# Norm gain moved from the input-projection weights to the activations, with the opening schedule, the Strassen operand sums and the weight-unit slots rearranged

A Trainium2 kernel in Tile, reviewed for correctness before it was run.

## The reference

~~~python
import jax, jax.numpy as jnp
from jax import lax
import numpy as np
D_MODEL = 1024
BATCH = 1
SEQ = 1024
DEPTH = 1
DEC_BATCH = 8
DEC_SEQ = 4
PAST_LEN = 8192
PAGE_SIZE = 128
D_MIX = D_MODEL
D_CONV = D_MIX // 2
CONV_HEADS = 8
D_POOL = D_MIX - D_CONV
POOL_WINDOWS = (2, 4, 8, 16)
N_POOL_GROUPS = len(POOL_WINDOWS)
POOL_GC = D_POOL // N_POOL_GROUPS
POOL_MAX = max(POOL_WINDOWS)
CONV_W = 3
D_IN = 4 * D_CONV + 2 * D_POOL
EPS = 1e-6
kernel_name = "hymba_conv_pool_decoder_step"
def _rmsnorm(x, g):
    xf = x.astype(jnp.float32)
    r = lax.rsqrt(jnp.mean(xf * xf, axis=-1, keepdims=True) + EPS)
    return (xf * r).astype(x.dtype) * g
def _mixer(h, conv_buf, pool_buf, n_past, w_in, conv_w, pool_w, pool_scale, w_out):
    bsz, s, _ = h.shape
    proj = jnp.einsum('bsd,de->bse', h, w_in)
    b_g, c_g, u, z_a, v, z_b = jnp.split(
        proj, [D_CONV, 2 * D_CONV, 3 * D_CONV, 4 * D_CONV, 4 * D_CONV + D_POOL], axis=-1)
    cu = c_g * u
    up = jnp.concatenate([conv_buf.astype(cu.dtype), cu], axis=1)
    yc = conv_w[0] * up[:, 0:s]
    for k in range(1, CONV_W):
        yc = yc + conv_w[k] * up[:, k:k + s]
    y_a = b_g * yc * jax.nn.silu(z_a)
    new_conv = up[:, -(CONV_W - 1):]
    vp = jnp.concatenate([pool_buf.astype(v.dtype), v], axis=1)
    vpf = vp.astype(jnp.float32)
    cs = jnp.concatenate([jnp.zeros((bsz, 1, D_POOL), jnp.float32),
                          jnp.cumsum(vpf, axis=1)], axis=1)
    cs_end = cs[:, POOL_MAX:POOL_MAX + s]
    pos = n_past + jnp.arange(s, dtype=jnp.int32) + 1
    means = []
    for gi, w in enumerate(POOL_WINDOWS):
        sl = slice(gi * POOL_GC, (gi + 1) * POOL_GC)
        wsum = cs_end[..., sl] - cs[:, POOL_MAX - w:POOL_MAX - w + s, sl]
        cnt = jnp.minimum(pos, w).astype(jnp.float32)[None, :, None]
        means.append(wsum / cnt)
    mean = jnp.concatenate(means, axis=-1)
    pooled = (mean - v.astype(jnp.float32)).astype(v.dtype)
    pooled = pooled.reshape(bsz, s, N_POOL_GROUPS, POOL_GC)
    pooled = jnp.einsum('bsgc,gcd->bsgd', pooled, pool_w).reshape(bsz, s, D_POOL)
    y_b = pooled * pool_scale * jax.nn.silu(z_b)
    new_pool = vp[:, -(POOL_MAX - 1):]
    y = jnp.einsum('bse,ed->bsd', jnp.concatenate([y_a, y_b], axis=-1), w_out)
    return y, new_conv, new_pool
def setup_inputs(seed: int = 0) -> dict:
    key = jax.random.key(seed)
    ks = jax.random.split(key, 12)
    f32 = jnp.float32
    x_prompt = jax.random.normal(ks[0], (BATCH, SEQ, D_MODEL), f32)
    x_sample = jax.random.normal(ks[1], (DEC_BATCH, DEC_SEQ, D_MODEL), f32)
    state_conv = jax.random.normal(ks[2], (DEPTH, DEC_BATCH, CONV_W - 1, D_CONV), f32)
    state_pool = jax.random.normal(ks[3], (DEPTH, DEC_BATCH, POOL_MAX - 1, D_POOL), f32)
    norm_g = 1.0 + 0.02 * jax.random.normal(ks[4], (DEPTH, D_MODEL), f32)
    w_in = jax.random.normal(ks[5], (DEPTH, D_MODEL, D_IN), f32) * D_MODEL ** -0.5
    conv_w = jax.random.normal(ks[6], (DEPTH, CONV_W, D_CONV), f32) * CONV_W ** -0.5
    pool_w = jax.random.normal(ks[7], (DEPTH, N_POOL_GROUPS, POOL_GC, POOL_GC), f32) * POOL_GC ** -0.5
    pool_scale = 1.0 + 0.02 * jax.random.normal(ks[8], (DEPTH, D_POOL), f32)
    w_out = jax.random.normal(ks[9], (DEPTH, D_MIX, D_MODEL), f32) * D_MIX ** -0.5
    final_g = 1.0 + 0.02 * jax.random.normal(ks[10], (D_MODEL,), f32)
    return {"x_prompt": x_prompt, "x_sample": x_sample,
            "state_conv": state_conv, "state_pool": state_pool,
            "norm_g": norm_g, "w_in": w_in, "conv_w": conv_w, "pool_w": pool_w,
            "pool_scale": pool_scale, "w_out": w_out, "final_g": final_g}
def reference(x_prompt, x_sample, state_conv, state_pool, norm_g, w_in, conv_w, pool_w,
              pool_scale, w_out, final_g):
    hp, hs = x_prompt, x_sample
    zero_conv = jnp.zeros((BATCH, CONV_W - 1, D_CONV), x_prompt.dtype)
    zero_pool = jnp.zeros((BATCH, POOL_MAX - 1, D_POOL), x_prompt.dtype)
    conv_p, pool_p, conv_s, pool_s = [], [], [], []
    for l in range(DEPTH):
        yp, ncp, npp = _mixer(_rmsnorm(hp, norm_g[l]), zero_conv, zero_pool, 0,
                              w_in[l], conv_w[l], pool_w[l], pool_scale[l], w_out[l])
        ys, ncs, nps = _mixer(_rmsnorm(hs, norm_g[l]), state_conv[l], state_pool[l], PAST_LEN,
                              w_in[l], conv_w[l], pool_w[l], pool_scale[l], w_out[l])
        hp = hp + yp
        hs = hs + ys
        conv_p.append(ncp); pool_p.append(npp); conv_s.append(ncs); pool_s.append(nps)
    y_prompt = _rmsnorm(hp, final_g)
    y_sample = _rmsnorm(hs, final_g)
    new_state_conv_p = jnp.stack(conv_p, axis=0)
    new_state_pool_p = jnp.stack(pool_p, axis=0)
    new_state_conv_s = jnp.stack(conv_s, axis=0)
    new_state_pool_s = jnp.stack(pool_s, axis=0)
    return (y_prompt, y_sample, new_state_conv_p, new_state_pool_p, new_state_conv_s, new_state_pool_s)
_drawn_inputs = setup_inputs
def setup_inputs(seed=0):
    import zlib
    import numpy as np
    out = dict(_drawn_inputs(seed))
    spreads = {}
    factors = {}
    for name, (base, spread) in spreads.items():
        noise = np.random.default_rng([zlib.crc32(name.encode()), seed]).standard_normal(out[name].shape)
        drawn = base * np.exp(spread * noise) if base else spread * noise
        out[name] = __import__('jax').numpy.asarray(drawn.astype(out[name].dtype))
    for name, factor in factors.items():
        out[name] = (out[name] * factor).astype(out[name].dtype)
    return out
~~~

## The kernel before

This version passed the check below.

~~~python
from contextlib import ExitStack
import concourse.bass as bass
import concourse.tile as tile
from concourse import mybir
from concourse._compat import with_exitstack
F32 = mybir.dt.float32
F32R = mybir.dt.float32r
AF = mybir.ActivationFunctionType
ALU = mybir.AluOpType
ET = mybir.EngineType
P = 128
D = 1024
KD = D // P
KH = KD // 2
SEQ = 1024
NB, NS = 8, 4
NSAMP = NB * NS
TOK = SEQ + NSAMP
NT = 3
TN = TOK // NT
NG = 4
NJ = 4
TAPS = 3
PM = 16
NWARM = 10
EPS = 1e-6
PAIRS = [(("v", 0), ("zb", 0)), (("c", 0), ("u", 0)), (("za", 0), ("b", 0)),
         (("v", 3), ("zb", 3)), (("c", 1), ("u", 1)), (("za", 1), ("b", 1)),
         (("v", 2), ("zb", 2)), (("c", 2), ("u", 2)), (("za", 2), ("b", 2)),
         (("v", 1), ("zb", 1)), (("c", 3), ("u", 3)), (("za", 3), ("b", 3))]
NP = len(PAIRS)
M_ORDER = [t for pair in PAIRS for t in pair]
NF = 2
M_BASE = {"b": 0, "c": 512, "u": 1024, "za": 1536, "v": 2048, "zb": 2560}
E_ORDER = [0, 4, 7, 1, 6, 2, 5, 3]
WF = NF * P + 1
NTT = 5
T0 = NTT * P
TC = TOK - T0
NTOK = (TOK + P - 1) // P
C_CW = 0
C_PS = C_CW + TAPS * NJ
C_CNT = C_PS + NG
C_FG = C_CNT + PM
C_ALL = C_FG + KD
@with_exitstack
def trunk(ctx, tc, xt, xres, xct, w_first, w_in, w_out, pool_w, par, fg, sconv, spool,
          yt, yc_out, nconv_p, npool_p, nconv_s, npool_s):
    nc = tc.nc
    cst = ctx.enter_context(tc.tile_pool(name="cst", bufs=1))
    xp = ctx.enter_context(tc.tile_pool(name="xp", bufs=1))
    wp = ctx.enter_context(tc.tile_pool(name="wp", bufs=1))
    tp = ctx.enter_context(tc.tile_pool(name="tp", bufs=9))
    sp = ctx.enter_context(tc.tile_pool(name="sp", bufs=3))
    sm = ctx.enter_context(tc.tile_pool(name="sm", bufs=2))
    ps = ctx.enter_context(tc.tile_pool(name="ps", bufs=8, space=bass.MemoryType.PSUM))
    cols = [slice(n * TN, (n + 1) * TN) for n in range(NT)]
    both = slice(0, 2 * TN)
    MUL, ADD = ALU.mult, ALU.add
    vt = nc.vector.tensor_tensor
    def tmp(name, dtype=F32):
        return tp.tile([P, TOK], dtype, tag="tmp", name=name)
    def snap(name):
        return sp.tile([P, TN], F32, tag="snap", name=name)
    def bank(name):
        return ps.tile([P, 512], F32, tag="ps", name=name)
    def xtile(tag, name):
        return xp.tile([P, 2, KH, TN], F32R, tag=tag, name=name)
    wz = nc.const_aps.tensor(1.0, [P, 512], mybir.dt.bfloat16)
    pw = bank("warm")
    for _ in range(NWARM):
        nc.tensor.matmul(pw, wz[:, 0:P], wz, start=True, stop=True)
    raw = {2: xp.tile([P, KD, TN], F32, tag="xa", name="raw_2"),
           1: xp.tile([P, KD, TN], F32, tag="xc", name="raw_1"),
           0: xp.tile([P, KD, TN], F32, tag="xd", name="raw_0")}
    wfraw = wp.tile([P, KD, WF], F32, tag="wraw", name="wfraw")
    def load_x(n, k, m):
        nc.sync.dma_start(raw[n][:, k:k + m, :], xt[:, n * KD + k:n * KD + k + m, :])
    for k, m in ((0, 1), (1, 1), (2, 1), (3, 1), (4, 2), (6, 2)):
        nc.sync.dma_start(wfraw[:, k:k + m, :], w_first[:, k:k + m, :])
        load_x(2, k, m)
    for n in (0, 1):
        for k in (0, 4):
            load_x(n, k, 4)
    wraw = {}
    def load_w(p):
        t = wp.tile([P, 4, KH * P], F32, tag="wraw", name=f"wraw_{p}")
        nc.sync.dma_start(t, w_in[:, 2 * p - 2:2 * p].rearrange("p t (h k) c -> p (t h) (k c)", h=2))
        wraw[p] = t
    eps = cst.tile([P, 1], F32, name="eps")
    nc.vector.memset(eps, EPS)
    warm = cst.tile([P, 1], F32, name="warm")
    nc.scalar.activation(warm[:, 0:1], eps, AF.Sqrt)
    ones = tmp("ones")[:, :P]
    nc.vector.memset(ones, 1.0)
    one = cst.tile([P, 1], F32, name="one")
    nc.vector.memset(one, 1.0)
    onesr = cst.tile([P, P], F32R, name="onesr")
    nc.vector.tensor_copy(onesr, ones)
    ident = sm.tile([P, 19 * NB], F32, tag="swin", name="ident")[:, :P]
    nc.gpsimd.memset(ident, 0.0)
    nc.gpsimd.affine_select(out=ident, in_=ident, compare_op=ALU.not_equal, fill=1.0, base=0,
                            pattern=[[-1, P]], channel_multiplier=1)
    ss = cst.tile([P, NTOK], F32, name="ss")
    nc.vector.memset(ss, 1.0)
    part = cst.tile([P, C_ALL], F32, name="part")
    scb = cst.tile([P, NJ, 6 * NB], F32, name="scb")
    spb = cst.tile([P, NG, 19 * NB], F32, name="spb")
    vb = cst.tile([P, PM + TOK], F32, name="vb")
    nc.vector.memset(vb[:, 0:PM], 0.0)
    up = cst.tile([P, 2 + TOK], F32, name="up")
    nc.vector.memset(up[:, 0:2], 0.0)
    ncp = cst.tile([P, NJ, 2], F32, name="ncp")
    npp = cst.tile([P, NG, PM - 1], F32, name="npp")
    R = cst.tile([P, TOK], F32, name="R")
    R2 = cst.tile([P, TOK], F32, name="R2")
    gain = cst.tile([P, KD], F32, name="gain")
    def split2(hi, lo, src):
        nc.scalar.activation(hi, src, AF.Copy)
        nc.vector.tensor_tensor(lo, src, hi.bitcast(F32), op=ALU.subtract)
    def split(dst, src):
        split2(dst[:, 0], dst[:, 1], src)
    A11, A12, A22 = xtile("xe", "A11"), xtile("xf", "A12"), xtile("xg", "A22")
    A21 = xtile("xb", "A21")
    pl = [xtile("xh", "pl_0"), xtile("xi", "pl_1")]
    blocks = {(0, 0): A11, (0, 1): A12, (1, 0): A21, (1, 1): A22, (2, 0): pl[0], (2, 1): pl[1]}
    def split_x(n, k, m):
        dst = blocks[n, k // KH]
        ks = slice(k % KH, k % KH + m)
        split2(dst[:, 0, ks], dst[:, 1, ks], raw[n][:, k:k + m])
    w0 = [wp.tile([P, 2, KH, 2 * P], F32R, tag="wt", bufs=5, name=f"w0_{h}") for h in range(2)]
    def prep_w0(k):
        t, q = w0[k // KH], k % KH
        src, g = wfraw[:, k, :2 * P], wfraw[:, k, 2 * P:]
        nc.scalar.activation(t[:, 0, q], src, AF.Copy, scale=g)
        nc.vector.scalar_tensor_tensor(t[:, 1, q], src, g, t[:, 0, q].bitcast(F32),
                                       op0=ALU.mult, op1=ALU.subtract)
    pm = {}
    def project_first(n, k):
        if k == 0:
            for i in range(2):
                pm[i, n] = bank(f"pm_{i}_{n}")[:, :TN]
        for s, (a, b) in enumerate(((0, 0), (1, 0), (0, 1))):
            for i in range(2):
                nc.tensor.matmul(pm[i, n], w0[k // KH][:, a, k % KH, i * P:(i + 1) * P],
                                 blocks[n, k // KH][:, b, k % KH],
                                 start=k == 0 and s == 0, stop=k == KD - 1 and s == 2)
    unit = {}
    tw = {}
    def gain_w(p):
        for k in range(KD):
            t = wraw[p][:, 0::2] if k < KH else wraw[p][:, 1::2]
            t = t[:, :, k % KH * P:(k % KH + 1) * P]
            nc.scalar.activation(t, t, AF.Copy, scale=gain[:, k:k + 1])
    def make_t(p):
        w = wraw[p]
        t = wp.tile([P, 4, KH * P], F32, tag="tw", name=f"tw_{p}")
        nc.vector.tensor_tensor(t[:, 0:2], w[:, 2:4], w[:, 0::2], op=ALU.subtract)
        nc.vector.tensor_tensor(t[:, 2], w[:, 3], t[:, 0], op=ALU.subtract)
        nc.vector.tensor_tensor(t[:, 3], w[:, 1], t[:, 2], op=ALU.subtract)
        tw[p] = t
    def make_unit(p, u):
        t = wp.tile([P, 2, 2, KH * P], F32R, tag="wt", bufs=5, name=f"w{u}_{p}")
        src = {"a": wraw, "b": wraw, "c": tw, "d": tw}[u][p][:, 0:2 if u in "ac" else 4][:, -2:]
        split(t, src)
        unit[p, u] = t
    WHERE = {"B21": ("a", 1), "B11": ("a", 0), "B12": ("b", 0), "B22": ("b", 1),
             "T1": ("c", 0), "T3": ("c", 1), "T2": ("d", 0), "T4": ("d", 1)}
    def block(pt, p, w, x, first, last):
        u, i = WHERE[w]
        t = unit[p, u]
        seq = [(k, a, b) for k in range(KH) for a, b in ((0, 1), (1, 0))]
        seq += [(k, 0, 0) for k in range(KH)]
        for s, (k, a, b) in enumerate(seq):
            nc.tensor.matmul(pt, t[:, a, i, k * P:(k + 1) * P], x[:, b, k],
                             start=first and s == 0, stop=last and s == len(seq) - 1,
                             skip_group_check=True)
    def load_rows(t, xk):
        nc.sync.dma_start(xk, xres[t * P:(t + 1) * P])
        return xk
    def square_rows(t, xk):
        nc.scalar.activation(xk, xk, AF.Square, accum_out=ss[:, t:t + 1])
    REST = 2 * TN - T0
    def squares_head(acc):
        sh = tmp("sq_h")[:, :KD * REST].rearrange("p (k c) -> p k c", k=KD)
        nc.scalar.activation(sh, raw[1][:, :, TN - REST:], AF.Square)
        return sh
    def sums_head(acc, sh):
        vt(sh[:, :4], sh[:, :4], sh[:, 4:], op=ADD)
        vt(sh[:, :2], sh[:, :2], sh[:, 2:4], op=ADD)
        vt(acc[:, :REST], sh[:, 0], sh[:, 1], op=ADD)
    def squares_last():
        sq = []
        for k in range(0, KD, 3):
            t = tmp(f"sq_{k}").rearrange("p (k c) -> p k c", c=TN)[:, :min(3, KD - k)]
            nc.scalar.activation(t, raw[2][:, k:min(k + 3, KD)], AF.Square)
            sq.append(t)
        return sq
    def sums_last(acc, sq):
        out = acc[:, REST:TC]
        vt(sq[0], sq[0], sq[1], op=ADD)
        vt(sq[0][:, :2], sq[0][:, :2], sq[2], op=ADD)
        yield
        vt(out, sq[0][:, 0], sq[0][:, 1], op=ADD)
        vt(out, out, sq[0][:, 2], op=ADD)
    def sums_rest(acc):
        pt = bank("rest")
        for t in range(NTT, NTOK):
            m = min(P, TOK - t * P)
            i = t - NTT
            nc.tensor.matmul(pt[:m, i:i + 1], acc[:, i * P:i * P + m], one, start=True, stop=True)
        nc.scalar.copy(ss[:, NTT:NTOK - 1], pt[:, :NTOK - 1 - NTT])
        nc.scalar.copy(ss[:NSAMP, NTOK - 1:], pt[:NSAMP, NTOK - 1 - NTT:NTOK - NTT])
    def rows():
        mru = sm.tile([P, 3, NTOK], F32, tag="mru", bufs=1, name="mru")
        ms, r, u = mru[:, 0], mru[:, 1], mru[:, 2]
        nc.vector.tensor_scalar(ms, ss, 1.0 / D, EPS, op0=ALU.mult, op1=ALU.add)
        nc.scalar.activation(u, ms, AF.Sqrt)
        nc.vector.reciprocal(r, u)
        nc.vector.tensor_tensor(u, ms, r, op=ALU.mult)
        nc.vector.tensor_tensor(u, u, r, op=ALU.mult)
        nc.vector.tensor_scalar(u, u, -0.5, 1.5, op0=ALU.mult, op1=ALU.add)
        nc.vector.tensor_tensor(r, r, u, op=ALU.mult)
        rh = sm.tile([P, NTOK], F32R, tag="rh", bufs=1, name="rh")
        nc.scalar.activation(rh, r, AF.Copy)
        vt(u, r, rh.bitcast(F32), op=ALU.subtract)
        dh, dl = (tp.tile([P, TOK], F32R, tag="tmp", name=f"diag_{a}") for a in range(2))
        for t in range(NTOK):
            m = min(P, TOK - t * P)
            nc.scalar.activation(dh[:, t * P:t * P + m], ident[:, :m], AF.Copy, scale=rh[:, t:t + 1].bitcast(F32))
            nc.vector.tensor_scalar(dl[:, t * P:t * P + m], ident[:, :m], u[:, t:t + 1], None, op0=ALU.mult)
        return dh, dl
    def rows_out(diag):
        for n in range(NT):
            pt = bank(f"pr_{n}")[:, :TN]
            for a in (1, 0):
                nc.tensor.matmul(pt, onesr, diag[a][:, cols[n]], start=a == 1, stop=a == 0)
            nc.scalar.copy(R[:, cols[n]], pt)
        nc.scalar.activation(R2, R, AF.Square)
    def sums_row(sums, name):
        w = sums.shape[1]
        pt = bank(f"pr_{name}")[:, :w]
        two = [tp.tile([P, TOK], F32R, tag="tmp", name=f"two_{a}_{name}")[:, :w] for a in range(2)]
        split2(two[0], two[1], sums)
        for a in (1, 0):
            nc.tensor.matmul(pt, onesr, two[a], start=a == 1, stop=a == 0)
        return pt
    def rows_rsqrt(out, pt, name):
        t = tp.tile([P, 512], F32, tag="tmp", name=f"rt_{name}")[:, :pt.shape[1]]
        nc.scalar.activation(t, pt, AF.Sqrt, scale=1.0 / D, bias=eps[:, 0:1])
        nc.vector.reciprocal(out, t)
        nc.vector.scalar_tensor_tensor(t, pt, D * EPS, out, op0=ALU.add, op1=ALU.mult)
        nc.vector.tensor_tensor(t, t, out, op=ALU.mult)
        nc.vector.tensor_scalar(t, t, -0.5 / D, 1.5, op0=ALU.mult, op1=ALU.add)
        nc.vector.tensor_tensor(out, out, t, op=ALU.mult)
    def silu(z):
        nc.scalar.activation(z, z, AF.Silu)
    done = []
    spill = []
    def finish_mix(m, name):
        done.append(m)
        if len(done) < KD:
            d = tc.dram_tile([P, TOK], F32, name=f"spill_{name}")
            nc.sync.dma_start(d, m)
            spill.append(d)
    pooled = {}
    szb = {}
    pws = cst.tile([P, 2, NG, P], F32R, name="pws")
    def after_v(g):
        w = 2 << g
        nc.scalar.copy(spb[:, g, 15 * NB:], vb[:, PM + SEQ:])
        nc.scalar.copy(npp[:, g, :], vb[:, PM + SEQ - 15:PM + SEQ])
        a, sa = vb, spb[:, g, :]
        bufs = [tmp(f"win_{g}_{z}") for z in range(min(g + 1, 2))]
        sbufs = [sm.tile([P, 19 * NB], F32, tag="swin", name=f"swin_{g}_{z}") for z in range(min(g + 1, 2))]
        st = 0
        for l in range(g + 1):
            s = 1 << l
            lo2 = 2 * s
            o, so = bufs[l % 2], sbufs[l % 2]
            nc.vector.tensor_tensor(o[:, lo2:PM + SEQ], a[:, lo2:PM + SEQ], a[:, lo2 - s:PM + SEQ - s], op=ALU.add)
            st += s
            nc.vector.tensor_tensor(so[:, st * NB:], sa[:, st * NB:], sa[:, (st - s) * NB:(19 - s) * NB], op=ALU.add)
            a, sa = o, so
        pt = tmp(f"pl_{g}")
        nc.vector.scalar_tensor_tensor(pt[:, 0:SEQ], a[:, PM:PM + SEQ], 1.0 / w, vb[:, PM:PM + SEQ],
                                       op0=ALU.mult, op1=ALU.subtract)
        nc.vector.scalar_tensor_tensor(pt[:, SEQ:], sa[:, 15 * NB:], 1.0 / w, spb[:, g, 15 * NB:],
                                       op0=ALU.mult, op1=ALU.subtract)
        e = w - 1
        ft = sm.tile([P, PM], F32, tag="first", bufs=1, name=f"first_{g}")
        nc.vector.tensor_tensor(ft[:, :e], a[:, PM:PM + e], part[:, C_CNT:C_CNT + e], op=ALU.mult)
        nc.vector.tensor_tensor(pt[:, 0:e], ft[:, :e], vb[:, PM:PM + e], op=ALU.subtract)
        two = [tmp(f"pooled_{g}_{a}", F32R) for a in range(2)]
        split2(two[0], two[1], pt)
        pooled[g] = two
    def pool_linear(g):
        m = tmp(f"yb_{g}")
        for n in range(NT):
            pt = bank(f"pp_{g}_{n}")
            for s, (a, b) in enumerate(((0, 1), (1, 0), (0, 0))):
                nc.tensor.matmul(pt[:, :TN], pws[:, a, g, :], pooled[g][b][:, cols[n]],
                                 start=(s == 0), stop=(s == 2))
            nc.vector.scalar_tensor_tensor(m[:, cols[n]], pt[:, :TN], part[:, C_PS + g:C_PS + g + 1],
                                           szb[g][:, cols[n]], op0=ALU.mult, op1=ALU.mult)
        finish_mix(m, f"b_{g}")
    keep = {}
    def after_u(j):
        nc.scalar.copy(scb[:, j, 2 * NB:], up[:, 2 + SEQ:])
        nc.scalar.copy(ncp[:, j, :], up[:, SEQ:SEQ + 2])
        yc = tmp(f"yc_{j}")
        cw = [part[:, C_CW + 4 * t + j:C_CW + 4 * t + j + 1] for t in range(TAPS)]
        nc.scalar.activation(yc[:, :SEQ], up[:, 0:SEQ], AF.Copy, scale=cw[0])
        nc.scalar.activation(yc[:, SEQ:], scb[:, j, 0:NSAMP], AF.Copy, scale=cw[0])
        for t in (1, 2):
            nc.vector.scalar_tensor_tensor(yc[:, :SEQ], up[:, t:t + SEQ], cw[t], yc[:, :SEQ],
                                           op0=ALU.mult, op1=ALU.add)
            nc.vector.scalar_tensor_tensor(yc[:, SEQ:], scb[:, j, t * NB:t * NB + NSAMP], cw[t],
                                           yc[:, SEQ:], op0=ALU.mult, op1=ALU.add)
        vt(yc, yc, R, op=MUL)
        keep["yc"] = yc
    def strassen(p, S1, S2, S3, S4, hooks):
        (q, j), (_, _) = PAIRS[p]
        if q == "v":
            left = vb[:, PM:]
            right = szb[j] = tmp(f"szb_{j}")
            scale = R
        elif q == "c":
            left, right = tmp(f"t_{j}"), tmp(f"um_{j}")
            scale = R2
        else:
            left, right = tmp(f"z_{j}"), tmp(f"y_{j}")
            scale = R
        n0, n1, n2 = cols
        def plain(i, name):
            pt = bank(name)[:, :TN]
            block(pt, p, ("B11", "B12")[i], pl[0], True, False)
            block(pt, p, ("B21", "B22")[i], pl[1], False, True)
            return pt
        a = bank(f"a_{p}")[:, :TN]
        s1 = snap(f"s1_{p}")
        block(a, p, "B11", A11, True, False)
        nc.scalar.copy(s1, a)
        b = bank(f"b_{p}")[:, :TN]
        block(b, p, "T2", S2, True, False)
        t1 = snap(f"t1_{p}")
        vt(t1, b, s1, op=ADD)
        c = bank(f"c_{p}")[:, :TN]
        block(c, p, "T1", S1, True, False)
        hooks.get("rest", lambda: None)()
        pL = plain(0, f"l_{p}")
        hooks.get("rows", lambda: None)()
        vt(left[:, n2], pL, scale[:, n2], op=MUL)
        block(a, p, "B21", A12, False, True)
        vt(left[:, n0], a, scale[:, n0], op=MUL)
        block(b, p, "T3", S3, False, False)
        t2 = snap(f"t2_{p}")
        vt(t2, b, s1, op=ADD)
        vt(right[:, n1], c, t2, op=ADD)
        hooks["early"]()
        pR = plain(1, f"r_{p}")
        if q == "v":
            vt(right[:, n2], pR, R[:, n2], op=MUL)
        elif q == "c":
            vt(up[:, 2 + 2 * TN:], pR, left[:, n2], op=MUL)
        else:
            nc.scalar.copy(right[:, n2], pR)
        hooks["middle"]()
        block(b, p, "T4", A22, False, True)
        vt(left[:, n1], b, s1, op=ADD)
        vt(left[:, n1], left[:, n1], scale[:, n1], op=MUL)
        block(c, p, "B22", S4, False, True)
        vt(right[:, n0], c, t1, op=ADD)
        hooks["late"]()
        if q == "v":
            after_v(j)
            vt(right[:, both], right[:, both], R[:, both], op=MUL)
            silu(right)
        elif q == "c":
            vt(up[:, 2:2 + 2 * TN], right[:, both], left[:, both], op=MUL)
            after_u(j)
        else:
            silu(left)
            vt(left, left, keep["yc"], op=MUL)
            vt(right, right, left, op=MUL)
            finish_mix(right, f"a_{j}")
    szb[0] = tmp("szb_0")
    heads = [vb[:, PM:], szb[0]]
    n0, n1, n2 = cols
    with tc.manual_schedule(engines={ET.PE, ET.Activation, ET.DVE, ET.Pool}):
        for k in range(KD):
            prep_w0(k)
            split_x(2, k, 1)
            project_first(2, k)
        nc.vector.tensor_copy(gain.rearrange("p (k o) -> p k o", o=1), wfraw[:, :, 2 * P:])
        load_w(1)
        nc.sync.dma_start(part, par)
        xk = [load_rows(t, q[:, :D]) for t, q in enumerate((R, R2, up[:, 2:]))]
        acc = tmp("acc")
        for n in (0, 1):
            for k in range(0, KD, 2):
                split_x(n, k, 2)
            for k in range(KD):
                project_first(n, k)
        sh = squares_head(acc)
        S1f, S3f, S2f = raw[1][:, KH:], raw[1][:, :KH], raw[0][:, :KH]
        vt(S1f, raw[1][:, :KH], raw[1][:, KH:], op=ADD)
        vt(S3f, raw[0][:, :KH], raw[1][:, :KH], op=ALU.subtract)
        gain_w(1)
        make_unit(1, "a")
        for i in range(2):
            nc.scalar.copy(heads[i][:, n2], pm[i, 2])
        sq = squares_last()
        vt(S2f, S1f, raw[0][:, :KH], op=ALU.subtract)
        make_t(1)
        make_unit(1, "b")
        load_w(2)
        S4f = [tp.tile([P, 2, TN], F32, tag="tmp", name=f"S4f_{h}") for h in range(2)]
        for h in range(2):
            vt(S4f[h], raw[0][:, KH + 2 * h:KH + 2 * h + 2], S2f[:, 2 * h:2 * h + 2], op=ALU.subtract)
        S1 = xtile("xa", "S1")
        split(S1, S1f)
        make_unit(1, "c")
        S3 = xtile("xb", "S3")
        split(S3, S3f)
        x34 = wp.tile([P, 2, D], F32, tag="wt", bufs=5, name="x34")
        xk += [load_rows(t, x34[:, t - 3]) for t in (3, 4)]
        for t in range(3):
            square_rows(t, xk[t])
        for n in (0, 1):
            for i in range(2):
                nc.scalar.copy(heads[i][:, cols[n]], pm[i, n])
        t_0, um = tmp("t_0"), tmp("um_0")
        def plain1(i):
            pt = bank(f"lr{i}_1")[:, :TN]
            block(pt, 1, ("B11", "B12")[i], pl[0], True, False)
            block(pt, 1, ("B21", "B22")[i], pl[1], False, True)
            return pt
        pL = plain1(0)
        pa, pb, pc = (bank(f"{q}_1")[:, :TN] for q in "abc")
        s1, t1, t2 = (snap(f"{q}_1") for q in ("s1", "t1", "t2"))
        block(pa, 1, "B11", A11, True, False)
        nc.scalar.copy(s1, pa)
        pR = plain1(1)
        block(pa, 1, "B21", A12, False, True)
        S2 = xtile("xc", "S2")
        split(S2, S2f)
        make_unit(1, "d")
        S4 = xtile("xd", "S4")
        for h in range(2):
            ks = slice(2 * h, 2 * h + 2)
            split2(S4[:, 0, ks], S4[:, 1, ks], S4f[h])
        nc.scalar.copy(t_0[:, n2], pL)
        block(pb, 1, "T2", S2, True, False)
        vt(t1, pb, s1, op=ADD)
        block(pc, 1, "T1", S1, True, False)
        sums = sums_last(acc, sq)
        gain_w(2)
        make_unit(2, "a")
        nc.scalar.copy(t_0[:, n0], pa)
        next(sums)
        block(pb, 1, "T3", S3, False, False)
        vt(t2, pb, s1, op=ADD)
        vt(um[:, n1], pc, t2, op=ADD)
        make_t(2)
        for t in (3, 4):
            square_rows(t, xk[t])
        vt(up[:, 2 + 2 * TN:], pR, t_0[:, n2], op=MUL)
        make_unit(2, "d")
        block(pb, 1, "T4", A22, False, True)
        vt(t_0[:, n1], pb, s1, op=ADD)
        block(pc, 1, "B22", S4, False, True)
        vt(um[:, n0], pc, t1, op=ADD)
        make_unit(2, "c")
        sums_head(acc, sh)
        for _ in sums:
            pass
        make_unit(2, "b")
        vt(up[:, 2:2 + 2 * TN], um[:, both], t_0[:, both], op=MUL)
    diag = []
    nc.sync.dma_start(scb[:, :, 0:2 * NB], sconv)
    nc.sync.dma_start(spb[:, :, 0:15 * NB], spool)
    def scale_heads():
        vt(up[:, 2:], up[:, 2:], R2, op=MUL)
        after_u(0)
        vt(vb[:, PM:], vb[:, PM:], R, op=MUL)
        vt(szb[0], szb[0], R, op=MUL)
        silu(szb[0])
        pwraw = tmp("pwraw")[:, :NG * P].rearrange("p (g c) -> p g c", c=P)
        nc.sync.dma_start(pwraw, pool_w)
        split(pws, pwraw)
        after_v(0)
    def rest():
        sums_rest(acc)
        diag.extend(rows())
    def rows_2():
        rows_out(diag)
    def pair(p):
        nxt = p + 1 < NP
        def early():
            if nxt:
                load_w(p + 1)
                gain_w(p + 1)
                make_t(p + 1)
                make_unit(p + 1, "a")
        def middle():
            if nxt:
                make_unit(p + 1, "d")
                make_unit(p + 1, "c")
        def late():
            if nxt:
                make_unit(p + 1, "b")
            if p == 2:
                scale_heads()
        hooks = {"early": early, "middle": middle, "late": late}
        if p == 2:
            hooks.update(rest=rest, rows=rows_2)
        strassen(p, S1, S2, S3, S4, hooks)
        if p == 3:
            pool_linear(0)
        if PAIRS[p - 1][0][0] == "v":
            pool_linear(PAIRS[p - 1][0][1])
    with tc.manual_schedule(engines={ET.PE}):
        for p in range(2, NP):
            pair(p)
    nc.sync.dma_start(npool_p, npp)
    nc.sync.dma_start(npool_s, spb[:, :, 4 * NB:])
    nc.sync.dma_start(nconv_p, ncp)
    nc.sync.dma_start(nconv_s, scb[:, :, 4 * NB:])
    wo, mix = {}, {}
    fgt = vb[:, :D]
    nc.sync.dma_start(fgt, fg.partition_broadcast(P))
    WO_TAG = [(wp, "wraw", 1), (wp, "tw", 1), (wp, "wt", 5), (wp, "wt", 5), (wp, "wt", 5),
              (wp, "wt", 5), (wp, "wt", 5), (xp, "xd", 1)]
    MIX_TAG = ["xe", "xc", "xa", "xf", "xb", "xh", "xi", "xg"]
    for k in range(KD):
        pool, tag, bufs = WO_TAG[k]
        wr = tp.tile([P, D], F32, tag="tmp", name=f"woraw_{k}")
        nc.sync.dma_start(wr, w_out[:, k])
        wo[k] = pool.tile([P, 2, D], F32R, tag=tag, bufs=bufs, name=f"wo_{k}")
        split(wo[k], wr)
        if k < KD - 1:
            mr = tmp(f"mixraw_{k}")
            nc.sync.dma_start(mr, spill[k])
        else:
            mr = done[k]
        mix[k] = xp.tile([P, 2, TOK], F32R, tag=MIX_TAG[k], name=f"mix_{k}")
        split(mix[k], mr)
    PASSES = ((1, 0), (0, 1), (0, 0))
    zt = {}
    def load_zt(t):
        zt[t] = tp.tile([P, D], F32, tag="tmp", name=f"zt_{t}")
        nc.sync.dma_start(zt[t], xres[t * P:(t + 1) * P])
    def pieces(t):
        cut = (0, 512, 768, 1024) if t == NTT - 1 else (0, 512, 1024)
        return [(slice(a, b), bank(f"po_{t}_{a}")[:, :b - a]) for a, b in zip(cut, cut[1:])]
    def out_mm(c, pt, t, k):
        for s, (a, b) in enumerate(PASSES):
            nc.tensor.matmul(pt, mix[k][:, b, t * P:(t + 1) * P], wo[k][:, a, c],
                             start=(k == 0 and s == 0), stop=(k == KD - 1 and s == 2))
    def out_tail(t, pcs):
        z = zt[t]
        last = t == NTT - 1
        ss = sm.tile([P, 3], F32, tag="ss", name=f"ss_{t}")
        for i, (c, pt) in enumerate(pcs):
            nc.vector.tensor_tensor(z[:, c], pt, z[:, c], op=ALU.add)
            nc.scalar.activation(pt, z[:, c], AF.Square, accum_out=ss[:, i:i + 1])
        rest = sm.tile([P, 2], F32, tag="rest", name=f"rest_{t}")
        if len(pcs) == 3:
            nc.vector.tensor_tensor(rest[:, 1:2], ss[:, 0:1], ss[:, 1:2], op=ALU.add)
        head = rest[:, 1:2] if len(pcs) == 3 else ss[:, 0:1]
        nc.vector.tensor_scalar(rest[:, 0:1], head, 1.0 / D, EPS, op0=ALU.mult, op1=ALU.add)
        nc.vector.tensor_scalar(rest[:, 1:2], rest[:, 0:1], -0.5, None, op0=ALU.mult)
        if last:
            for c, _ in pcs[:-1]:
                nc.vector.tensor_tensor(z[:, c], z[:, c], fgt[:, c], op=ALU.mult)
            G, H = 384, pcs[-1][0].start
            zg = tp.tile([P, D - H], F32, tag="tmp", name="zg")
            nc.gpsimd.tensor_tensor(zg, z[:, H:], fgt[:, H:], op=ALU.mult)
        i = len(pcs) - 1
        four = sm.tile([P, 4], F32, tag="four", name=f"four_{t}")
        s1, h, r, u = (four[:, q:q + 1] for q in range(4))
        nc.scalar.activation(s1, ss[:, i:i + 1], AF.Sqrt, scale=1.0 / D, bias=rest[:, 0:1])
        nc.vector.scalar_tensor_tensor(h, ss[:, i:i + 1], -0.5 / D, rest[:, 1:2], op0=ALU.mult, op1=ALU.add)
        nc.vector.reciprocal(r, s1)
        nc.vector.tensor_scalar(u, r, r[:, 0:1], h[:, 0:1], op0=ALU.mult, op1=ALU.mult)
        nc.vector.scalar_tensor_tensor(r, u, 1.5, r, op0=ALU.add, op1=ALU.mult)
        rows = slice(t * P, (t + 1) * P)
        if last:
            nc.vector.tensor_scalar(z[:, :G], z[:, :G], r[:, 0:1], None, op0=ALU.mult)
            nc.scalar.activation(z[:, G:H], z[:, G:H], AF.Copy, scale=r[:, 0:1])
            nc.vector.tensor_scalar(z[:, H:], zg, r[:, 0:1], None, op0=ALU.mult)
            nc.sync.dma_start(yt[rows, :G], z[:, :G])
            nc.scalar.dma_start(yt[rows, G:], z[:, G:])
        else:
            nc.vector.scalar_tensor_tensor(z, z, r[:, 0:1], fgt, op0=ALU.mult, op1=ALU.mult)
            nc.sync.dma_start(yt[rows], z)
    zc = {}
    def load_zc(d):
        t = tp.tile([P, 2, TC], F32, tag="tmp", name=f"zc_{d}")
        nc.sync.dma_start(t, xct[:, d:d + 2, :])
        for q in range(2):
            zc[d + q] = t[:, q, :]
        zc[d, 2] = t
    first = [0, 1, 2]
    for t in first:
        load_zt(t)
    pcs = {t: pieces(t) for t in first}
    for k in range(KD):
        for t in first:
            for c, pt in pcs[t]:
                out_mm(c, pt, t, k)
    for t in first:
        out_tail(t, pcs[t])
    for d in range(0, KD, 2):
        load_zc(d)
    accc = R2[:, :TC]
    for d in range(KD):
        pt = bank(f"pc_{d}")[:, :TC]
        for k in range(KD):
            for s, (a, b) in enumerate(PASSES):
                nc.tensor.matmul(pt, wo[k][:, a, d * P:(d + 1) * P], mix[k][:, b, T0:],
                                 start=(k == 0 and s == 0), stop=(k == KD - 1 and s == 2))
        nc.vector.tensor_tensor(zc[d], pt, zc[d], op=ALU.add)
        if d == 0:
            nc.scalar.activation(accc, zc[d], AF.Square)
        else:
            nc.scalar.activation(pt, zc[d], AF.Square)
            nc.vector.tensor_tensor(accc, pt, accc, op=ALU.add)
    def chan_tail():
        rc = R[:, :TC]
        rows_rsqrt(rc, sums_row(accc, "c"), "c")
        for d0, m in ((0, 2), (2, 2), (4, 2), (6, 2)):
            for d in range(d0, d0 + m):
                nc.vector.scalar_tensor_tensor(zc[d], zc[d], part[:, C_FG + d:C_FG + d + 1], rc,
                                               op0=ALU.mult, op1=ALU.mult)
            nc.sync.dma_start(yc_out[:, d0:d0 + m, :], zc[d0, m])
    for t in range(len(first), NTT):
        load_zt(t)
    for t in range(len(first), NTT):
        p2 = pieces(t)
        for i, (c, pt) in enumerate(p2):
            for k in range(KD):
                out_mm(c, pt, t, k)
            if t == len(first) and i == 0:
                chan_tail()
        out_tail(t, p2)
_INS = [
    ("xt", (P, NT * KD, TN)), ("xres", (T0, D)), ("xct", (P, KD, TC)), ("w_first", (P, KD, WF)),
    ("w_in", (P, len(M_ORDER) - NF, KD, P)),
    ("w_out", (P, KD, D)), ("pool_w", (P, NG, P)), ("par", (P, C_ALL)), ("fg", (D,)),
    ("sconv", (P, NJ, 2 * NB)), ("spool", (P, NG, 15 * NB)),
]
_OUTS = [
    ("yt", (T0, D)), ("yc", (P, KD, TC)), ("nconv_p", (P, NJ, 2)), ("npool_p", (P, NG, PM - 1)),
    ("nconv_s", (P, NJ, 2 * NB)), ("npool_s", (P, NG, 15 * NB)),
]
def _lay_out(x_prompt, x_sample, state_conv, state_pool, norm_g, w_in, conv_w, pool_w,
             pool_scale, w_out, final_g):
    import numpy as np
    f = lambda a: np.asarray(a, dtype=np.float32)
    x = np.concatenate([f(x_prompt)[0], f(x_sample).transpose(1, 0, 2).reshape(NSAMP, D)], axis=0)
    xt = x.reshape(NT, TN, KD, P).transpose(3, 0, 2, 1).reshape(P, NT * KD, TN)
    xct = x[T0:].reshape(TC, KD, P).transpose(2, 1, 0)
    w = f(w_in)[0]
    wi = np.stack([
        w[:, M_BASE[q] + i * P:M_BASE[q] + (i + 1) * P].reshape(KD, P, P).transpose(1, 0, 2)
        for q, i in M_ORDER], axis=1)
    wf = np.concatenate([wi[:, :NF].transpose(0, 2, 1, 3).reshape(P, KD, NF * P),
                         f(norm_g)[0].reshape(KD, P).T[:, :, None]], axis=2)
    wo = f(w_out)[0].reshape(KD, P, D)[E_ORDER].transpose(1, 0, 2)
    par = np.concatenate([
        f(conv_w)[0].reshape(TAPS * NJ, P).T,
        f(pool_scale)[0].reshape(NG, P).T,
        np.broadcast_to((1.0 / np.arange(1, PM + 1)).astype(np.float32), (P, PM)),
        f(final_g).reshape(KD, P).T,
    ], axis=1)
    sc = f(state_conv)[0].reshape(NB, 2, NJ, P).transpose(3, 2, 1, 0).reshape(P, NJ, 2 * NB)
    sp = f(state_pool)[0].reshape(NB, 15, NG, P).transpose(3, 2, 1, 0).reshape(P, NG, 15 * NB)
    arrays = dict(xt=xt, xres=x[:T0], xct=xct, w_first=wf, w_in=wi[:, NF:], w_out=wo,
                  pool_w=f(pool_w)[0].transpose(1, 0, 2), par=par, fg=f(final_g), sconv=sc, spool=sp)
    return {f"in_{n}_dram": np.ascontiguousarray(arrays[n]) for n, _ in _INS}
def _give_back(r):
    import numpy as np
    yt, yc, ncp, npp, ncs, nps = (np.asarray(r[f"out_{n}_dram"]) for n, _ in _OUTS)
    c = np.ascontiguousarray
    y = np.concatenate([yt, yc.transpose(2, 1, 0).reshape(TC, D)], axis=0)
    return (
        c(y[:SEQ].reshape(1, SEQ, D)),
        c(y[SEQ:].reshape(NS, NB, D).transpose(1, 0, 2)),
        c(ncp.transpose(2, 1, 0).reshape(1, 1, 2, NJ * P)),
        c(npp.transpose(2, 1, 0).reshape(1, 1, 15, NG * P)),
        c(ncs.reshape(P, NJ, 2, NB).transpose(3, 2, 1, 0).reshape(1, NB, 2, NJ * P)),
        c(nps.reshape(P, NG, 15, NB).transpose(3, 2, 1, 0).reshape(1, NB, 15, NG * P)),
    )
def kernel(**inputs):
    import concourse.bacc as _bacc
    from concourse.bass_utils import run_bass_kernel_spmd as _run
    arrays = _lay_out(**inputs)
    nc = _bacc.Bacc("TRN2", target_bir_lowering=False, num_devices=1, dynamic_dma_scratch_size=1024)
    args = [nc.dram_tensor(f"in_{n}_dram", s, F32, kind="ExternalInput").ap() for n, s in _INS]
    args += [nc.dram_tensor(f"out_{n}_dram", s, F32, kind="ExternalOutput").ap() for n, s in _OUTS]
    with tile.TileContext(nc) as tc:
        trunk(tc, *args)
    r = _run(nc, [arrays], core_ids=[0])
    return _give_back(r.results[0])
~~~

## The change

The norm gain is now applied once to the activations while they are split into high and low float32r parts, so the per-pair `gain_w` pass over eleven weight pairs goes away. The sums S1 to S4 are rebuilt from the raw activations, with the gain fused into `scalar_tensor_tensor` for S1, S2 and S4, using S2 = A22 − S3 and S1 = A11 + S2. The opening loads and projects token blocks 2 and 0 together, which gives the tensor engine more work per arriving chunk. The five rotating weight buffers become five named tags, with a `slot` map that puts each new unit in the buffer whose old unit retires first.

~~~diff
--- before.py
+++ after.py
@@ -55,9 +55,10 @@
     sm = ctx.enter_context(tc.tile_pool(name="sm", bufs=2))
     ps = ctx.enter_context(tc.tile_pool(name="ps", bufs=8, space=bass.MemoryType.PSUM))
     cols = [slice(n * TN, (n + 1) * TN) for n in range(NT)]
     both = slice(0, 2 * TN)
-    MUL, ADD = ALU.mult, ALU.add
+    MUL, ADD, SUB = ALU.mult, ALU.add, ALU.subtract
+    n0, n1, n2 = cols
     vt = nc.vector.tensor_tensor
     def tmp(name, dtype=F32):
         return tp.tile([P, TOK], dtype, tag="tmp", name=name)
     def snap(name):
@@ -75,14 +76,15 @@
            0: xp.tile([P, KD, TN], F32, tag="xd", name="raw_0")}
     wfraw = wp.tile([P, KD, WF], F32, tag="wraw", name="wfraw")
     def load_x(n, k, m):
         nc.sync.dma_start(raw[n][:, k:k + m, :], xt[:, n * KD + k:n * KD + k + m, :])
-    for k, m in ((0, 1), (1, 1), (2, 1), (3, 1), (4, 2), (6, 2)):
+    GROUPS = ((0, 1), (1, 2), (3, 2), (5, 3))
+    for k, m in GROUPS:
         nc.sync.dma_start(wfraw[:, k:k + m, :], w_first[:, k:k + m, :])
-        load_x(2, k, m)
-    for n in (0, 1):
-        for k in (0, 4):
-            load_x(n, k, 4)
+        for n in (2, 0):
+            load_x(n, k, m)
+    for k in (0, 4):
+        load_x(1, k, 4)
     wraw = {}
     def load_w(p):
         t = wp.tile([P, 4, KH * P], F32, tag="wraw", name=f"wraw_{p}")
         nc.sync.dma_start(t, w_in[:, 2 * p - 2:2 * p].rearrange("p t (h k) c -> p (t h) (k c)", h=2))
@@ -123,19 +125,22 @@
     A11, A12, A22 = xtile("xe", "A11"), xtile("xf", "A12"), xtile("xg", "A22")
     A21 = xtile("xb", "A21")
     pl = [xtile("xh", "pl_0"), xtile("xi", "pl_1")]
     blocks = {(0, 0): A11, (0, 1): A12, (1, 0): A21, (1, 1): A22, (2, 0): pl[0], (2, 1): pl[1]}
-    def split_x(n, k, m):
-        dst = blocks[n, k // KH]
-        ks = slice(k % KH, k % KH + m)
-        split2(dst[:, 0, ks], dst[:, 1, ks], raw[n][:, k:k + m])
-    w0 = [wp.tile([P, 2, KH, 2 * P], F32R, tag="wt", bufs=5, name=f"w0_{h}") for h in range(2)]
-    def prep_w0(k):
-        t, q = w0[k // KH], k % KH
-        src, g = wfraw[:, k, :2 * P], wfraw[:, k, 2 * P:]
-        nc.scalar.activation(t[:, 0, q], src, AF.Copy, scale=g)
-        nc.vector.scalar_tensor_tensor(t[:, 1, q], src, g, t[:, 0, q].bitcast(F32),
-                                       op0=ALU.mult, op1=ALU.subtract)
+    def split_x(n, k, g):
+        dst, src = blocks[n, k // KH], raw[n][:, k]
+        hi, lo = (dst[:, a, k % KH] for a in range(2))
+        nc.scalar.activation(hi, src, AF.Copy, scale=g)
+        nc.vector.scalar_tensor_tensor(lo, src, g, hi.bitcast(F32), op0=MUL, op1=SUB)
+    def wtile(i, shape, name, dtype=F32R):
+        return wp.tile(shape, dtype, tag=f"wt{i}", name=name)
+    w0 = [wtile(h, [P, 2, KH, 2 * P], f"w0_{h}") for h in range(2)]
+    def prep_w0(k0, m):
+        for h in range(2):
+            a, b = max(k0, h * KH), min(k0 + m, (h + 1) * KH)
+            if a < b:
+                q = slice(a - h * KH, b - h * KH)
+                split2(w0[h][:, 0, q], w0[h][:, 1, q], wfraw[:, a:b, :2 * P])
     pm = {}
     def project_first(n, k):
         if k == 0:
             for i in range(2):
@@ -145,23 +150,25 @@
                 nc.tensor.matmul(pm[i, n], w0[k // KH][:, a, k % KH, i * P:(i + 1) * P],
                                  blocks[n, k // KH][:, b, k % KH],
                                  start=k == 0 and s == 0, stop=k == KD - 1 and s == 2)
     unit = {}
+    slot = {}
     tw = {}
-    def gain_w(p):
-        for k in range(KD):
-            t = wraw[p][:, 0::2] if k < KH else wraw[p][:, 1::2]
-            t = t[:, :, k % KH * P:(k % KH + 1) * P]
-            nc.scalar.activation(t, t, AF.Copy, scale=gain[:, k:k + 1])
-    def make_t(p):
+    def make_t(p, steps=(0, 1)):
         w = wraw[p]
-        t = wp.tile([P, 4, KH * P], F32, tag="tw", name=f"tw_{p}")
-        nc.vector.tensor_tensor(t[:, 0:2], w[:, 2:4], w[:, 0::2], op=ALU.subtract)
-        nc.vector.tensor_tensor(t[:, 2], w[:, 3], t[:, 0], op=ALU.subtract)
-        nc.vector.tensor_tensor(t[:, 3], w[:, 1], t[:, 2], op=ALU.subtract)
-        tw[p] = t
+        if 0 in steps:
+            tw[p] = wp.tile([P, 4, KH * P], F32, tag="tw", name=f"tw_{p}")
+        t = tw[p]
+        if 0 in steps:
+            vt(t[:, 0:2], w[:, 2:4], w[:, 0::2], op=SUB)
+        if 1 in steps:
+            vt(t[:, 2], w[:, 3], t[:, 0], op=SUB)
+            vt(t[:, 3], w[:, 1], t[:, 2], op=SUB)
     def make_unit(p, u):
-        t = wp.tile([P, 2, 2, KH * P], F32R, tag="wt", bufs=5, name=f"w{u}_{p}")
+        if p not in slot:
+            q = slot[p - 1]
+            slot[p] = {"a": q["spare"], "d": q["a"], "c": q["c"], "b": q["d"], "spare": q["b"]}
+        t = wtile(slot[p][u], [P, 2, 2, KH * P], f"w{u}_{p}")
         src = {"a": wraw, "b": wraw, "c": tw, "d": tw}[u][p][:, 0:2 if u in "ac" else 4][:, -2:]
         split(t, src)
         unit[p, u] = t
     WHERE = {"B21": ("a", 1), "B11": ("a", 0), "B12": ("b", 0), "B22": ("b", 1),
@@ -330,9 +337,8 @@
             scale = R2
         else:
             left, right = tmp(f"z_{j}"), tmp(f"y_{j}")
             scale = R
-        n0, n1, n2 = cols
         def plain(i, name):
             pt = bank(name)[:, :TN]
             block(pt, p, ("B11", "B12")[i], pl[0], True, False)
             block(pt, p, ("B21", "B22")[i], pl[1], False, True)
@@ -385,53 +391,53 @@
             vt(right, right, left, op=MUL)
             finish_mix(right, f"a_{j}")
     szb[0] = tmp("szb_0")
     heads = [vb[:, PM:], szb[0]]
-    n0, n1, n2 = cols
     with tc.manual_schedule(engines={ET.PE, ET.Activation, ET.DVE, ET.Pool}):
-        for k in range(KD):
-            prep_w0(k)
-            split_x(2, k, 1)
-            project_first(2, k)
+        for k0, m in GROUPS:
+            prep_w0(k0, m)
+            for k in range(k0, k0 + m):
+                for n in (2, 0):
+                    split_x(n, k, wfraw[:, k, 2 * P:])
+                    project_first(n, k)
         nc.vector.tensor_copy(gain.rearrange("p (k o) -> p k o", o=1), wfraw[:, :, 2 * P:])
+        gk = [gain[:, k:k + 1] for k in range(KD)]
         load_w(1)
         nc.sync.dma_start(part, par)
         xk = [load_rows(t, q[:, :D]) for t, q in enumerate((R, R2, up[:, 2:]))]
+        slot[1] = {"a": 2, "b": 3, "d": 4, "c": 0}
+        slot[2] = {"a": 1, "d": 2, "c": 0, "b": 4, "spare": 3}
         acc = tmp("acc")
-        for n in (0, 1):
-            for k in range(0, KD, 2):
-                split_x(n, k, 2)
-            for k in range(KD):
-                project_first(n, k)
+        for k in range(KD):
+            split_x(1, k, gk[k])
+            project_first(1, k)
         sh = squares_head(acc)
-        S1f, S3f, S2f = raw[1][:, KH:], raw[1][:, :KH], raw[0][:, :KH]
-        vt(S1f, raw[1][:, :KH], raw[1][:, KH:], op=ADD)
-        vt(S3f, raw[0][:, :KH], raw[1][:, :KH], op=ALU.subtract)
-        gain_w(1)
+        S3f, S2f, S1f = raw[1][:, :KH], raw[1][:, KH:], raw[0][:, :KH]
+        vt(S3f, raw[0][:, :KH], raw[1][:, :KH], op=SUB)
         make_unit(1, "a")
+        for k in range(KH):
+            nc.scalar.activation(S3f[:, k], S3f[:, k], AF.Copy, scale=gk[k])
+        for k in range(KH):
+            nc.vector.scalar_tensor_tensor(S2f[:, k], S2f[:, k], gk[KH + k], S3f[:, k], op0=MUL, op1=SUB)
+        make_t(1)
+        make_unit(1, "b")
         for i in range(2):
             nc.scalar.copy(heads[i][:, n2], pm[i, 2])
         sq = squares_last()
-        vt(S2f, S1f, raw[0][:, :KH], op=ALU.subtract)
-        make_t(1)
-        make_unit(1, "b")
-        load_w(2)
-        S4f = [tp.tile([P, 2, TN], F32, tag="tmp", name=f"S4f_{h}") for h in range(2)]
-        for h in range(2):
-            vt(S4f[h], raw[0][:, KH + 2 * h:KH + 2 * h + 2], S2f[:, 2 * h:2 * h + 2], op=ALU.subtract)
-        S1 = xtile("xa", "S1")
-        split(S1, S1f)
-        make_unit(1, "c")
+        make_unit(1, "d")
+        S2 = xtile("xa", "S2")
+        split(S2, S2f)
         S3 = xtile("xb", "S3")
         split(S3, S3f)
-        x34 = wp.tile([P, 2, D], F32, tag="wt", bufs=5, name="x34")
+        make_unit(1, "c")
+        x34 = wtile(1, [P, 2, D], "x34", F32)
         xk += [load_rows(t, x34[:, t - 3]) for t in (3, 4)]
-        for t in range(3):
+        load_w(2)
+        for k in range(KH):
+            nc.vector.scalar_tensor_tensor(S1f[:, k], S1f[:, k], gk[k], S2f[:, k], op0=MUL, op1=ADD)
+        for t in (3, 4, 2):
             square_rows(t, xk[t])
-        for n in (0, 1):
-            for i in range(2):
-                nc.scalar.copy(heads[i][:, cols[n]], pm[i, n])
-        t_0, um = tmp("t_0"), tmp("um_0")
+        t_0, um = tmp("t_0"), up[:, 2:]
         def plain1(i):
             pt = bank(f"lr{i}_1")[:, :TN]
             block(pt, 1, ("B11", "B12")[i], pl[0], True, False)
             block(pt, 1, ("B21", "B22")[i], pl[1], False, True)
@@ -442,41 +448,45 @@
         block(pa, 1, "B11", A11, True, False)
         nc.scalar.copy(s1, pa)
         pR = plain1(1)
         block(pa, 1, "B21", A12, False, True)
-        S2 = xtile("xc", "S2")
-        split(S2, S2f)
-        make_unit(1, "d")
+        S4f = [tp.tile([P, 2, TN], F32, tag="tmp", name=f"S4f_{h}") for h in range(2)]
+        for k in range(KH):
+            nc.vector.scalar_tensor_tensor(S4f[k // 2][:, k % 2], raw[0][:, KH + k], gk[KH + k], S2f[:, k],
+                                           op0=MUL, op1=SUB)
+        S1 = xtile("xc", "S1")
+        split(S1, S1f)
+        make_unit(2, "a")
+        for n in (0, 1):
+            for i in range(2):
+                nc.scalar.copy(heads[i][:, cols[n]], pm[i, n])
+        block(pb, 1, "T2", S2, True, False)
+        vt(t1, pb, s1, op=ADD)
         S4 = xtile("xd", "S4")
         for h in range(2):
             ks = slice(2 * h, 2 * h + 2)
             split2(S4[:, 0, ks], S4[:, 1, ks], S4f[h])
+        block(pc, 1, "T1", S1, True, False)
         nc.scalar.copy(t_0[:, n2], pL)
-        block(pb, 1, "T2", S2, True, False)
-        vt(t1, pb, s1, op=ADD)
-        block(pc, 1, "T1", S1, True, False)
-        sums = sums_last(acc, sq)
-        gain_w(2)
-        make_unit(2, "a")
+        make_t(2, (0,))
         nc.scalar.copy(t_0[:, n0], pa)
-        next(sums)
         block(pb, 1, "T3", S3, False, False)
         vt(t2, pb, s1, op=ADD)
         vt(um[:, n1], pc, t2, op=ADD)
-        make_t(2)
-        for t in (3, 4):
+        make_t(2, (1,))
+        make_unit(2, "d")
+        for t in range(2):
             square_rows(t, xk[t])
-        vt(up[:, 2 + 2 * TN:], pR, t_0[:, n2], op=MUL)
-        make_unit(2, "d")
         block(pb, 1, "T4", A22, False, True)
         vt(t_0[:, n1], pb, s1, op=ADD)
+        make_unit(2, "c")
         block(pc, 1, "B22", S4, False, True)
         vt(um[:, n0], pc, t1, op=ADD)
-        make_unit(2, "c")
+        for _ in sums_last(acc, sq):
+            pass
         sums_head(acc, sh)
-        for _ in sums:
-            pass
         make_unit(2, "b")
+        vt(up[:, 2 + 2 * TN:], pR, t_0[:, n2], op=MUL)
         vt(up[:, 2:2 + 2 * TN], um[:, both], t_0[:, both], op=MUL)
     diag = []
     nc.sync.dma_start(scb[:, :, 0:2 * NB], sconv)
     nc.sync.dma_start(spb[:, :, 0:15 * NB], spool)
@@ -499,9 +509,8 @@
         nxt = p + 1 < NP
         def early():
             if nxt:
                 load_w(p + 1)
-                gain_w(p + 1)
                 make_t(p + 1)
                 make_unit(p + 1, "a")
         def middle():
             if nxt:
@@ -529,16 +538,16 @@
     nc.sync.dma_start(nconv_s, scb[:, :, 4 * NB:])
     wo, mix = {}, {}
     fgt = vb[:, :D]
     nc.sync.dma_start(fgt, fg.partition_broadcast(P))
-    WO_TAG = [(wp, "wraw", 1), (wp, "tw", 1), (wp, "wt", 5), (wp, "wt", 5), (wp, "wt", 5),
-              (wp, "wt", 5), (wp, "wt", 5), (xp, "xd", 1)]
+    WO_TAG = [(wp, "wraw"), (wp, "tw")]
+    WO_TAG += [(wp, f"wt{slot[NP - 1][u]}") for u in ("spare", "a", "c", "d", "b")] + [(xp, "xd")]
     MIX_TAG = ["xe", "xc", "xa", "xf", "xb", "xh", "xi", "xg"]
     for k in range(KD):
-        pool, tag, bufs = WO_TAG[k]
+        pool, tag = WO_TAG[k]
         wr = tp.tile([P, D], F32, tag="tmp", name=f"woraw_{k}")
         nc.sync.dma_start(wr, w_out[:, k])
-        wo[k] = pool.tile([P, 2, D], F32R, tag=tag, bufs=bufs, name=f"wo_{k}")
+        wo[k] = pool.tile([P, 2, D], F32R, tag=tag, name=f"wo_{k}")
         split(wo[k], wr)
         if k < KD - 1:
             mr = tmp(f"mixraw_{k}")
             nc.sync.dma_start(mr, spill[k])
~~~

## The check

The check is the build for the chip, then a run in the instruction-level simulator with its race detector on. The run must end, and the outputs must be finite and agree with the reference within bounds. The ways it can end:

A. it passes
B. a data race: two accesses to the same memory (SBUF, PSUM or DRAM) that nothing orders, a PSUM bank conflict among them
C. a semaphore race: a wait that different increments can meet, or an increment or clear that is not ordered with a wait and can change what the wait sees
D. deadlock or hang: instructions wait on each other for ever, whether the build finds the cycle, the simulator stops, or the run times out
E. NaN or inf turns up in an output or on the way
F. wrong values: finite, but they differ from the reference by more than the check allows
G. a read of memory that was never written or still holds another tile's data, or an access out of bounds
H. the build refuses the kernel: no space, an operand or instruction that the hardware rules do not allow, or a check of the builder such as low-precision accumulation
I. the chip stops the program with an error

## The review, before the run

**Algebra of the gain.** This is the first risk, because the S sums mix low and high K halves.
- `split_x` forms g·x for every block, so A11, A12, A21, A22 and `pl` all carry the gain. `w0` and all `wraw` stay raw, and no `gain_w` call remains.
- S3 = g(A11−A21): the subtraction is followed by the per-k `AF.Copy, scale=gk[k]`.
- S2 takes `gk[KH + k]` on A22 and subtracts the already scaled S3f.
- S1 = g·A11 + S2 = A21+A22. S4 = `raw[0][:, KH + k]`·`gk[KH + k]` − S2.
- All four equal the old definitions. The T sums use raw weights, which is consistent.

**Squares need ungained x.** `squares_head` reads `raw[1]` before `vt(S3f, ...)` overwrites it. `squares_last` reads `raw[2]`, which is never modified. Tokens 0..639 come from row loads. REST = 64 and TC = 416, so `acc` is filled by 64 + 352 columns.

**Activation slots (bufs=1).** It is enough here that every earlier accessor precedes the new first write in code order.
- xa: `raw[2]` is last read by `squares_last`, before S2.
- xb: A21 is last read by `project_first(1, 3)`, before S3.
- xc: `raw[1]` is last read by the S4f loop, before `split(S1, S1f)`.
- xd: `raw[0]` is last read by `split(S1, S1f)`, before S4.

**Weight slots.** This area deserves the least trust.
- wt0 goes w0[0] → c1 → c2. The c1 write follows all `project_first` calls; c2 follows T1 and T3.
- wt1 goes w0[1] → x34 → a2. The squares of rows 3 and 4 precede `make_unit(2, "a")`.
- wt2 goes a1 → d2, after the pa "B21" block. wt4 goes d1 → b2, after T4.
- wt3 holds b1 and is the spare of pair 2. It becomes a3 after pair 1's B22.
- In general, `early` writes a into the buffer of b from pair p−1. `middle` writes d over a_p (finished at the B21 block) and c over c_p (finished at T3). `late` writes b over d_p (finished at T4). All are retired by then.
- `slot[2]` is set by hand with a "spare", so the recurrence starts at 3. `slot[11]` exists when `WO_TAG` reads it, and its five entries are distinct.
- wraw and tw: the readers of pair p are all issued before pair p+1's load or `make_t`. Splitting `make_t(2)` keeps one tile.

**PSUM.**
- warm, six `pm` and `lr0_1` make eight banks. `pa` takes the warm bank.
- `lr1_1` and `pb` need the two `pm[.,2]` banks, copied early. `pc` needs `pm[0,0]`, copied before it in code.
- Each open group has its own bank, so no start flag can clear another group's bits, as the Trainium skill's page "PSUM — Partial Sum Buffer" requires.
- No vector instruction has two PSUM inputs. `pc` is read for `um[:, n1]` before its B22 block.

**tmp slots.** First-write order is ones, sq_h, szb_0, three sq, two S4f, t_0, acc. That is ten tiles in nine slots, and `ones` is released at the start. `um_0` no longer takes a slot.

**`um` aliasing `up`.** Row block 2 is loaded into `up[:, 2:]` and squared before any `um` write, in tracked dependencies. The final product is exactly in place. Columns from 2+2·TN are written directly from `pR`, and the zero prefix is untouched.

**R and R2.** Their row squares moved later but still precede `rows_out` in pair 2.

**Schedule.** In the manual block every dependency and slot release points backward in code, so the in-order engines cannot form a cycle. The SP loads of x34 and `load_w(2)` wait only on earlier work.

**Shapes, space and numerics.**
- GROUPS covers 1+2+2+3 = 8 chunks, and `prep_w0(3, 2)` splits correctly across the halves.
- Five tags of 8 KiB per partition equal the old five buffers.
- The fused multiply-subtract split was already used for `w0`. Extra rounding is at fp32 level, with gains near 1.

Chances: A 91%, B 1%, C 1%, D 3%, E 0.5%, F 2%, G 0.5%, H 1%, I 0%.
Forecast: A.

## The result

The version passed the check. It also gave the right result on a Trainium2 chip.

## An earlier try

An earlier version of this change deadlocked:

~~~text
DeadlockException: Deadlock detected!
Tile wraw_3_765 (needed by I-766, InstDMACopy from kernel.py::90) is waiting for a slot of tag 'wraw' of pool 'wp' (bufs=1); all of that tag's slots are held by wraw_2_406.
Tile S1_497 (needed by I-498, InstActivation from kernel.py::121) is waiting for a slot of tag 'xc' of pool 'xp' (bufs=1); all of that tag's slots are held by raw_1_88.
If the tiles on a line above must be live at the same time, raise bufs= for their tag or give some of them another tag.
  line 713, in kernel: with tile.TileContext(nc) as tc:
~~~

From that version to this one:

~~~diff
--- before.py
+++ after.py
@@ -434,9 +434,9 @@
         load_w(2)
         for k in range(KH):
             nc.vector.scalar_tensor_tensor(S1f[:, k], S1f[:, k], gk[k], S2f[:, k], op0=MUL, op1=ADD)
-        for t in (3, 4):
+        for t in (3, 4, 2):
             square_rows(t, xk[t])
-        t_0, um = tmp("t_0"), tmp("um_0")
+        t_0, um = tmp("t_0"), up[:, 2:]
         def plain1(i):
             pt = bank(f"lr{i}_1")[:, :TN]
             block(pt, 1, ("B11", "B12")[i], pl[0], True, False)
@@ -449,12 +449,12 @@
         nc.scalar.copy(s1, pa)
         pR = plain1(1)
         block(pa, 1, "B21", A12, False, True)
-        S1 = xtile("xc", "S1")
-        split(S1, S1f)
         S4f = [tp.tile([P, 2, TN], F32, tag="tmp", name=f"S4f_{h}") for h in range(2)]
         for k in range(KH):
             nc.vector.scalar_tensor_tensor(S4f[k // 2][:, k % 2], raw[0][:, KH + k], gk[KH + k], S2f[:, k],
                                            op0=MUL, op1=SUB)
+        S1 = xtile("xc", "S1")
+        split(S1, S1f)
         make_unit(2, "a")
         for n in (0, 1):
             for i in range(2):
@@ -481,7 +481,6 @@
         make_unit(2, "c")
         block(pc, 1, "B22", S4, False, True)
         vt(um[:, n0], pc, t1, op=ADD)
-        square_rows(2, xk[2])
         for _ in sums_last(acc, sq):
             pass
         sums_head(acc, sh)
~~~

## Why

**The `xc` slot decides it.** `raw[1]` owns the only slot of tag `xc`, and `S2f` and `S3f` are views of it. Its last reader is the S4f loop, which reads `S2f[:, k]`. The loop now stands above `S1 = xtile("xc", "S1")` and `split(S1, S1f)`, so when S1 is first written every reader of `raw[1]` is earlier in code.

The earlier try had these two the other way round. The split's high half, an activation, came first and waited for `raw_1` to give up the slot. The S4f loop came later, on DVE. On that engine's fixed order it sat behind the split's low half, which reads the high half. So the high half waited for the S4f loop, and the loop waited behind the low half. The tool says this: "Tile S1_497 (needed by I-498, InstActivation from kernel.py::121) is waiting for a slot of tag 'xc' of pool 'xp' (bufs=1); all of that tag's slots are held by raw_1_88."

The `wraw_3` line of that report is a consequence. `load_w(3)` comes in pair 2, and `wraw_2` is still held because its readers, from `make_unit(2, "a")` on, stand behind the stuck split.

**The alias `um = up[:, 2:]`.** Row block 2 is loaded into `up[:, 2:]`, and `square_rows` overwrites its input with the squares. `for t in (3, 4, 2):` puts that before the first write of `um`. At its old place, after `vt(um[:, n0], pc, t1, op=ADD)`, the square would have summed and overwritten projection results: wrong values with no slot involved (not run). The closing product into `up[:, 2:2 + 2 * TN]` reads and writes the same elements, so it needs no further order.

**Weight buffers.**
- `x34` takes `wt1`, and unit a of pair 2 takes it next. The squares of rows 3 and 4 precede `make_unit(2, "a")`. Placed after it, ACT would wait on its own later instruction (not run).
- Had `slot[2]` given unit a buffer 3, it would wait for pair 1's B22 block, the last reader of b. That block needs S4, whose split follows on ACT: a cycle (not run).
- From pair 3 on, the `slot` map gives a the spare buffer, which held b two pairs earlier, and gives d, c and b the buffers of the previous pair's a, c and d. Each old unit's last block is issued before the hook that rewrites its buffer.

**Gain.** S3 is scaled with `gk[k]` after the subtraction of raw low halves. S2 and S4 scale raw high halves with `gk[KH + k]` and subtract operands that are already scaled. Using `gk[k]` in the S2 line would give finite wrong products (not run). `squares_head` runs before `S3f` overwrites `raw[1]`, and `raw[2]` is never changed, so the norm still sees x without gain.

**PSUM.** Each open accumulation group has its own bank and begins with a start flag. `pc`'s first block, T1, comes after the four `heads` copies that free the banks of blocks 0 and 1.

**What is not settled.** Three edits separate the earlier try from this version. The report accounts for the reordering of S1 and S4f. It does not name tag `tmp`, so nothing shows that `um` had to leave that pool. The error margin and any gain in speed are not printed.

## On a chip

This version was also run on a Trainium2 chip and gave the right result, so little is left open about its values there. By the Trainium skill's PSUM page the accumulate bits persist from whatever ran before on the core; the code does not rely on that state, because each accumulation group starts with `start` true. No chip timing is shown.

## The review in hindsight

The forecast was right. The step that decided it is the line "`raw[1]` is last read by the S4f loop, before `split(S1, S1f)`", which names the very pair of statements that the earlier try had in the wrong order. The alias was also closed at the right point: row block 2 is squared "before any `um` write".

One flaw is real. The review said of the weight slots that they deserve the least trust. The deadlock shown was in the activation slots, where S1 to S4 take over single-buffer tags, and the old tiles of two of them, `raw[1]` and `raw[0]`, are also read through views. The `xc` hand-over got one line, with no word on what the opposite order would do, though it is the tightest of the four: the S4f loop, which reads `raw[1]` through the view `S2f`, stands directly above the first write of S1.

The closing claim that every dependency "points backward in code" rests on the lists above it, which go through the tags one by one.

## What to carry to other kernels

When a tile takes over a single-buffer tag under a fixed engine order, list every reader and writer of the old tile, views included, and check that each stands above the new tile's first write; the earlier try failed because one loop stood below it. In a deadlock report with several lines, look for the line whose waiter comes first in code, since later waits may only follow from it. When a buffer becomes an alias of another, check in-place operations on the old contents as well as plain reads.
